# A change to a kernel

A Trainium2 kernel in Tile. Each change is traced through the code before it is run; then its result is given, and at the end why.

## The inputs

From the reference program:

~~~python
D_MODEL = 2048
BATCH = 1
SEQ = 512
DEPTH = 1
POOL_WINDOWS = (2, 4, 8, 16)
N_POOL_GROUPS = len(POOL_WINDOWS)
POOL_GROUP_WIDTH = D_MODEL // 8
POOL_WIDTH = N_POOL_GROUPS * POOL_GROUP_WIDTH
HEAD_DIM = 128
N_HEADS = D_MODEL // (2 * HEAD_DIM)
ATTN_WIDTH = N_HEADS * HEAD_DIM
Q_BLOCK = 128
N_BRANCHES = 2
BRANCH_WIDTH = POOL_WIDTH
IN_WIDTH = POOL_WIDTH + 3 * ATTN_WIDTH + N_HEADS
N_EXPERTS = 16
N_EXPERT_GROUPS = 4
EXPERTS_PER_GROUP = N_EXPERTS // N_EXPERT_GROUPS
TOP_K = 2
D_EXPERT = D_MODEL // 2
DISPATCH_BLOCK = 128
N_MOD = 6
EPS = 1e-6
kernel_name = "hybrid_pool_fox_grouped_moe_adaln"
_drawn_inputs = setup_inputs
def setup_inputs(seed: int = 0) -> dict:
    key = jax.random.key(seed)
    ks = jax.random.split(key, 20)
    nrm = jax.random.normal
    D = D_MODEL
    return {
        "x": nrm(ks[0], (BATCH, SEQ, D), jnp.float32),
        "c": nrm(ks[1], (BATCH, D), jnp.float32),
        "w_ada": nrm(ks[2], (DEPTH, D, N_MOD * D), jnp.float32) * (0.5 * D ** -0.5),
        "b_ada": 0.01 * nrm(ks[3], (DEPTH, N_MOD * D), jnp.float32),
        "norm_mix": 1.0 + 0.1 * nrm(ks[4], (DEPTH, D), jnp.float32),
        "norm_moe": 1.0 + 0.1 * nrm(ks[5], (DEPTH, D), jnp.float32),
        "w_in": nrm(ks[6], (DEPTH, D, IN_WIDTH), jnp.float32) * D ** -0.5,
        "b_forget": 3.0 + 0.5 * nrm(ks[7], (DEPTH, N_HEADS), jnp.float32),
        "w_pool": nrm(ks[8], (DEPTH, N_POOL_GROUPS, POOL_GROUP_WIDTH, POOL_GROUP_WIDTH), jnp.float32) * POOL_GROUP_WIDTH ** -0.5,
        "pool_scale": 1.0 + 0.1 * nrm(ks[9], (DEPTH, POOL_WIDTH), jnp.float32),
        "w_branch": nrm(ks[10], (DEPTH, N_BRANCHES, BRANCH_WIDTH, D), jnp.float32) * BRANCH_WIDTH ** -0.5,
        "w_gate": nrm(ks[11], (DEPTH, D, N_BRANCHES * D), jnp.float32) * D ** -0.5,
        "b_gate": 0.01 * nrm(ks[12], (DEPTH, N_BRANCHES * D), jnp.float32),
        "w_out": nrm(ks[13], (DEPTH, D, D), jnp.float32) * D ** -0.5,
        "w_router": nrm(ks[14], (D, N_EXPERTS), jnp.float32) * D ** -0.5,
        "b_router": 0.01 * nrm(ks[15], (N_EXPERTS,), jnp.float32),
        "w_exp_gate": nrm(ks[16], (DEPTH, N_EXPERTS, D, D_EXPERT), jnp.float32) * D ** -0.5,
        "w_exp_up": nrm(ks[17], (DEPTH, N_EXPERTS, D, D_EXPERT), jnp.float32) * D ** -0.5,
        "w_exp_down": nrm(ks[18], (DEPTH, N_EXPERTS, D_EXPERT, D), jnp.float32) * D_EXPERT ** -0.5,
        "norm_final": 1.0 + 0.1 * nrm(ks[19], (D,), jnp.float32),
    }
def setup_inputs(seed=0):
    import zlib
    import numpy as np
    out = dict(_drawn_inputs(seed))
    spreads = {}
    factors = {'b_ada': 2.71, 'b_gate': 46.703, 'pool_scale': 2.769}
    for name, (base, spread) in spreads.items():
        noise = np.random.default_rng([zlib.crc32(name.encode()), seed]).standard_normal(out[name].shape)
        drawn = base * np.exp(spread * noise) if base else spread * noise
        out[name] = __import__('jax').numpy.asarray(drawn.astype(out[name].dtype))
    for name, factor in factors.items():
        out[name] = (out[name] * factor).astype(out[name].dtype)
    return out
~~~

## The kernel

This version passes the check below. Parts that the changes do not touch are left out, as marked.

~~~python
import math
from contextlib import ExitStack
import concourse.bass as bass
import concourse.tile as tile
from concourse import mybir
from concourse._compat import with_exitstack
from concourse.masks import make_identity
F32 = mybir.dt.float32
F32R = mybir.dt.float32r
BF16 = mybir.dt.bfloat16
I32 = mybir.dt.int32
AF = mybir.ActivationFunctionType
ALU = mybir.AluOpType
AX = mybir.AxisListType
PSUM = bass.MemoryType.PSUM
P = 128
D = 2048
T = 512
NB = T // P
KD = D // P
H = 8
E = 16
FE = 1024
IN_W = 4104
MOD_W = 6 * D
EPS = 1e-6
BIG = 1e30
class Raw:
    def __init__(self, load, users):
# ... lines 30 to 36 stand in the diff
    waiting, late = [], []
    def products():
# ... lines 39 to 44 stand in the diff
        while nl < n:
            r = items[nl].raw
            if r is not None and r.tile is None:
                if held == bufs:
                    break
                r.tile = r.load()
                held += 1
            nl += 1
        if it.split:
            it.split()
        if it.raw is not None:
            it.raw.users -= 1
            held -= it.raw.users == 0
        if it.mm:
            waiting.append(it)
            if len(waiting) > split_ahead:
                products()
    while waiting:
        products()
    while late:
        late.pop(0)()
@with_exitstack
def trunk_kernel(ctx: ExitStack, tc: tile.TileContext, x, c, w_ada, b_ada, norm_mix, norm_moe, w_in,
                 b_forget, w_pool, pool_scale, w_branch, w_gate, b_gate, w_out, w_router, b_router,
                 w_exp_gate, w_exp_up, w_exp_down, norm_final, out, dbg=None):
    nc = tc.nc
    pe, act, dve, gp, sp = nc.tensor, nc.scalar, nc.vector, nc.gpsimd, nc.sync
    ctx.enter_context(tc.manual_schedule())
    x2d = x.rearrange("b t d -> (b t) d")
    out2d = out.rearrange("b t d -> (b t) d")
    wada = w_ada.rearrange("l k m -> (l k) m")
    win = w_in.rearrange("l k m -> (l k) m")
    wgate = w_gate.rearrange("l k m -> (l k) m")
    wout = w_out.rearrange("l k m -> (l k) m")
    zrows = tc.dram_tile([T, D], F32, name="zrows")
    acc = tc.dram_tile([T + P, D], F32, name="acc")
    modd = tc.dram_tile([2, KD, P], F32, name="modd")
    glob = ctx.enter_context(tc.tile_pool(name="glob", bufs=1, side="left"))
    ident = glob.tile([P, P], F32, name="ident")
    make_identity(nc, ident)
    ones = glob.tile([P, P], F32, name="ones")
    dve.memset(ones, 1.0)
    epst = glob.tile([P, 1], F32, name="epst")
    dve.memset(epst, EPS)
    vT = glob.tile([P, 88], F32, name="vT")
    bT = glob.tile([P, 96], F32, name="bT")
    modT = glob.tile([P, 96], F32, name="modT")
    cact = glob.tile([P, KD], F32, name="cact")
    aT = glob.tile([P, KD], F32, name="aT")
    aM = glob.tile([P, KD], F32, name="aM")
    rstd = glob.tile([P, NB], F32, name="rstd")
    ssq2 = glob.tile([P, NB * 8], F32, name="ssq2")
    wr = glob.tile([P, KD, E], F32, name="wr")
    act.dma_start(wr, w_router.rearrange("(k p) e -> p k e", p=P))
    cntw = glob.tile([P, 64], F32, name="cntw")
    gp.iota(cntw, pattern=[[0, 4], [1, 16]], base=1, channel_multiplier=0, allow_small_or_imprecise_dtypes=True)
    dve.reciprocal(cntw, cntw)
    for g in range(4):
        dve.tensor_scalar(cntw[:, g * 16:(g + 1) * 16], cntw[:, g * 16:(g + 1) * 16], float(2 << g), None,
                          op0=ALU.mult)
    brow = glob.tile([P, E], F32, name="brow")
    act.dma_start(brow, bass.AP(tensor=b_router.tensor, offset=b_router.offset, ap=[[0, P], [1, E]]))
    prio = glob.tile([P, E], F32, name="prio")
    gp.iota(prio, pattern=[[-1, E]], base=E, channel_multiplier=0, allow_small_or_imprecise_dtypes=True)
    tokid = glob.tile([P, NB], F32, name="tokid")
    gp.iota(tokid, pattern=[[P, NB]], base=0, channel_multiplier=1, allow_small_or_imprecise_dtypes=True)
    slot1 = glob.tile([P, P], F32, name="slot1")
    gp.iota(slot1, pattern=[[1, P]], base=1, channel_multiplier=0, allow_small_or_imprecise_dtypes=True)
    spare = glob.tile([P, 1], F32, name="spare")
    gp.iota(spare, pattern=[[0, 1]], base=T, channel_multiplier=1, allow_small_or_imprecise_dtypes=True)
    nspare = glob.tile([P, 1], F32, name="nspare")
    dve.tensor_scalar(nspare, spare, -1.0, None, op0=ALU.mult)
# ... lines 117 to 119 left out
    gp.memset(striu, 1.0)
    gp.affine_select(striu, striu, pattern=[[1, P]], compare_op=ALU.is_gt, fill=0.0, base=0, channel_multiplier=-1)
# ... lines 122 to 127 left out
    hpool = h_stack.enter_context(tc.tile_pool(name="hpool", bufs=1, side="left"))
    hh = hpool.tile([P, KD, T], F32R, name="hh")
    hl = hpool.tile([P, KD, T], F32R, name="hl")
    ring = {}
    def open_ring(name, raws, splits):
# ... lines 133 to 135 left out
        ring["pool"] = stack.enter_context(tc.tile_pool(name=name, bufs=1, side="left", reuse_waits="tile"))
# ... lines 137 to 139 left out
    psB = ps_stack.enter_context(tc.tile_pool(name="psB", bufs=1, space=PSUM))
    def pair(i):
        return psB.tile([P, 1024], F32, name=f"pp{i}", tag=f"pp{i}")
    def raw_tile():
        return ring["pool"].tile([P, 2048], F32, name="raw", tag="raw", bufs=ring["raws"])
    def split_tiles(raw, n):
# ... lines 146 to 148 left out
        dve.tensor_tensor(lo[:, :n], raw[:, :n], hi[:, :n].bitcast(F32), ALU.subtract)
# ... lines 150 to 155 left out
    apool = a_stack.enter_context(tc.tile_pool(name="apool", bufs=1, side="right"))
# ... lines 157 to 164 left out
    pv = pair(3)
# ... lines 166 to 171 left out
    xnT = apool.tile([P, KD, T], F32, name="xnT")
    sq = apool.tile([P, 1024], F32, name="sq")
    ssq = apool.tile([P, 2 * NB], F32, name="ssq")
    def newton_rstd(r, s, tmp):
        dve.tensor_scalar(s, s, 1.0 / D, EPS, op0=ALU.mult, op1=ALU.add)
# ... lines 177 to 180 left out
        dve.tensor_scalar(tmp, tmp, -0.5, 1.5, op0=ALU.mult, op1=ALU.add)
# ... lines 182 to 190 left out
    for b in range(NB):
        for hf in range(2):
            xh = xt[b][:, hf * 1024:(hf + 1) * 1024]
            dve.tensor_scalar(xh, xh, rstd[:, b:b + 1], None, op0=ALU.mult)
            pt = pair((2 * b + hf) % 3)
# ... lines 196 to 202 left out
    st = {}
    def ada_a_item(g, q):
# ... lines 205 to 212 left out
        raw = Raw(load, 1)
        def split():
# ... lines 215 to 218 left out
            for kk in range(4):
                k = 4 * q + kk
                s = cact[:, k:k + 1]
                if k >= KP:
                    adraw[k] = r[:, kk]
                    continue
                if k == 0 and g == 0:
                    dve.tensor_scalar(a, r[:, kk], s, None, op0=ALU.mult)
                elif k == 0:
                    act.activation(a, r[:, kk], AF.Copy, scale=s)
                else:
                    dve.scalar_tensor_tensor(a, r[:, kk], s, a, op0=ALU.mult, op1=ALU.add)
        return Item(raw, split, None)
    def ada_a_fin1(g):
        def split():
            if g == 0:
                st["accp"] = [pair(3)]
            misc = st["accp"][-1][:, 512:]
            a = adacc.pop(g)
            k0 = 2 * g
            for s in range(2):
                for kk in range(2):
                    i = 2 * s + kk
                    cols = slice(s * GW + kk * P, s * GW + (kk + 1) * P)
                    for k in range(KP, KD):
                        pe.matmul(misc[:, i:i + 1], lhsT=adraw[k][:, cols], rhs=cact[:, k:k + 1],
                                  start=k == KP, stop=False)
                    pe.matmul(misc[:, i:i + 1], lhsT=a[:, cols], rhs=ones[:, 0:1], start=False, stop=True)
# ... lines 247 to 249 left out
            dve.scalar_tensor_tensor(aT[:, k0:k0 + 2], scaleA[:, k0:k0 + 2], 1.0, nmixT[:, k0:k0 + 2],
                                     op0=ALU.add, op1=ALU.mult)
            for k in (k0, k0 + 1):
                h32[k] = apool.tile([P, T], F32, name="h32", tag="h32", bufs=2)
# ... lines 254 to 257 left out
        return Item(None, split, None)
    h32 = {}
    def ada_a_fin2(g):
        def split():
            for k in (2 * g, 2 * g + 1):
                dve.tensor_tensor(hl[:, k, :], h32.pop(k), hh[:, k, :].bitcast(F32), ALU.subtract)
        return Item(None, split, None)
    FIRST = [(0, 0), (1, 0), (0, 1), (1, 1), (0, 2), (1, 2), (0, 3)]
    def win_a_items(g):
# ... lines 267 to 273 left out
        raw = Raw(load, 2)
        def item(kk):
            k = 2 * g + kk
            cell = {}
            def split():
                cell["w"] = split_tiles(raw.tile[:, kk * 1024:(kk + 1) * 1024], 896)
            def mm():
                hi, lo = cell["w"]
                if k == 0:
                    st["accp"] = [pair(0), pair(1), pair(2)] + st["accp"]
                for i, (isk, h) in enumerate(FIRST):
                    o = st["accp"][i // 2][:, (i % 2) * 512:(i % 2) * 512 + 512]
                    w0 = isk * 512 + h * P
                    mm3(o, hi[:, w0:w0 + P], lo[:, w0:w0 + P], hh[:, k, :], hl[:, k, :], k == 0,
                        k == KD - 1)
            return [Item(raw, split), Item(None, mm)]
# ... lines 290 to 315 left out
    ampool = am_stack.enter_context(tc.tile_pool(name="ampool", bufs=1, side="right", reuse_waits="tile"))
    bh = ampool.tile([P, H, T], F32R, name="bh")
    bl = ampool.tile([P, H, T], F32R, name="bl")
    fpool = am_stack.enter_context(tc.tile_pool(name="fpool", bufs=1, side="right", reuse_waits="tile"))
    fa = fpool.tile([P, 8192], F32, name="fa")
    vt = fa[:, 0:4096].rearrange("p (b c) -> p b c", b=NB)
    prob = fa[:, 4096:5376]
    probT = fa[:, 5376:6656]
    lfa, lfb = fa[:, 6656:6688], fa[:, 6688:6720]
    bfrow = fa[:, 6720:6728]
    srow = fa[:, 6728:6744]
    triones = fa[:, 6784:7296]
    merged = fa.rearrange("p (n t) -> p n t", n=KD)
    UP = 16
    UW = T + UP
    fb = fpool.tile([P, 4 * 2 * UW], F32, name="fb")
    uall = fb.rearrange("p (g j t) -> p g j t", g=4, j=2)
    ft_stack = ctx.enter_context(ExitStack())
    ftpool = ft_stack.enter_context(tc.tile_pool(name="ftpool", bufs=1, side="left", reuse_waits="tile"))
    ft2 = ftpool.tile([40, T], F32R, name="ft2")
# ... lines 336 to 338 left out
    gp.memset(triones, 1.0)
    gp.affine_select(triones[:, 0:P], triones[:, 0:P], pattern=[[1, P]], compare_op=ALU.is_ge, fill=0.0,
                     base=0, channel_multiplier=-1)
    gp.memset(cmask, 0.0)
    gp.affine_select(cmask, cmask, pattern=[[-1, P]], compare_op=ALU.is_ge, fill=-BIG, base=0,
                     channel_multiplier=1)
    gp.memset(ft2.bitcast(F32), 0.0)
    gp.memset(nsel.bitcast(F32), 0.0)
    act.dma_start(bfrow, bass.AP(tensor=b_forget.tensor, offset=b_forget.offset, ap=[[0, P], [1, H]]))
    def mixer_consts():
        for p0 in (0, 32):
            act.activation(nsel[p0:p0 + H], ident[p0:p0 + H, p0:p0 + H, None].to_broadcast([H, H, P]),
                           AF.Copy, scale=-1.0)
        dve.tensor_copy(identb, ident)
    def qk_slot(h, isk):
        o = (2 * (h % 4) + isk) * T
        return fb[:, o:o + T]
    def put_qk(h, isk, ps):
        if isk:
            dve.tensor_copy(qk_slot(h, 1), ps)
        else:
            act.activation(qk_slot(h, 0), ps, AF.Copy, scale=1.0 / math.sqrt(P))
    rot = {"ids": [0, 1, 2, 3], "i": 0}
    def next_pair():
        i = rot["ids"][rot["i"] % len(rot["ids"])]
        rot["i"] += 1
        return pair(i)
    def pair_items(w, col0, mh, ml, post, nk=KD, take=None):
        items, cell = [], {}
        for q in range(nk // 8):
# ... lines 369 to 374 left out
            for hf in range(2):
                def split(raw=raw, hf=hf, q=q):
                    cell[q, hf] = split_tiles(raw.tile[:, hf * 1024:(hf + 1) * 1024], 1024)
                def mm(hf=hf, q=q):
# ... lines 379 to 382 left out
                    for j in range(2):
                        for kk in range(4):
                            k = q * 8 + hf * 4 + kk
                            ws = slice(kk * 256 + j * P, kk * 256 + (j + 1) * P)
                            mm3(ps[:, j * T:(j + 1) * T], hi[:, ws], lo[:, ws], mh[:, k, :], ml[:, k, :],
                                k == 0, k == nk - 1)
                items.append(Item(raw, split, mm))
        items[-1].after.append(lambda: post(cell["ps"]))
        return items
    def v_items():
        items = []
        for cg in range(3):
            cell = {}
            c0 = 3072 + 344 * cg
            for q in range(4):
# ... lines 398 to 403 left out
                for hf in range(2):
                    def split(raw=raw, hf=hf, q=q, cell=cell):
                        cell[q, hf] = split_tiles(raw.tile[:, hf * 688:(hf + 1) * 688], 688)
                    def mm(hf=hf, q=q, cell=cell, cg=cg):
# ... lines 408 to 410 left out
                        for b in range(NB):
                            o = cell["ps"][b // 2][:, (b % 2) * 512:(b % 2) * 512 + 344]
                            for kk in range(2):
                                k = q * 4 + hf * 2 + kk
                                ws = slice(kk * 344, (kk + 1) * 344)
                                sh, sl = hh[:, k, b * P:(b + 1) * P], hl[:, k, b * P:(b + 1) * P]
                                pe.matmul(o, lhsT=sh, rhs=hi[:, ws], start=k == 0, stop=False)
                                pe.matmul(o, lhsT=sh, rhs=lo[:, ws], start=False, stop=False)
                                pe.matmul(o, lhsT=sl, rhs=hi[:, ws], start=False, stop=k == KD - 1)
                    items.append(Item(raw, split, mm))
            def post(cell=cell, cg=cg):
                n = min(344, 1024 - 344 * cg)
                for b in range(NB):
                    o = cell["ps"][b // 2][:, (b % 2) * 512:(b % 2) * 512 + 344]
                    act.activation(vt[:, b, 344 * cg:344 * cg + n], o[:, :n], AF.Copy)
                    if cg == 2:
                        dve.tensor_add(lfa[:, b * H:(b + 1) * H], o[:, n:n + H], bfrow)
            items[-1].after.append(post)
        return items
    def forget():
        dve.tensor_scalar(lfb, lfa, -1.0, None, op0=ALU.mult)
        dve.tensor_tensor(lfb, lfa, lfb, ALU.min)
        act.activation(lfb, lfb, AF.Exp)
        act.activation(lfb, lfb, AF.Ln, bias=1.0)
        dve.scalar_tensor_tensor(lfb, lfa, 0.0, lfb, op0=ALU.min, op1=ALU.subtract)
    def forget_sum():
        ps = pair(3)
        f = ps[0:H, 512:1024]
        for b in range(NB):
            pe.matmul(f[:, b * P:], lhsT=lfb[:, b * H:(b + 1) * H], rhs=triones[:, 0:T - b * P],
                      start=b == 0, stop=b == NB - 1)
        act.activation(ft2[0:H, :], f, AF.Copy)
        dve.tensor_tensor(ft2[32:32 + H, :], f, ft2[0:H, :].bitcast(F32), ALU.subtract)
    POFF = [1152, 896, 512, 0]
    def att_scores(h):
        p2, p3 = pair(2), pair(3)
        at = [p2[:, 896:1024], p3[:, 0:256], p2[:, 512:896], p2[:, 0:512]]
        cell = att[h] = {"p2": p2, "p3": p3}
        q, k = qk_slot(h, 0), qk_slot(h, 1)
        for i in (3, 2, 1, 0):
            n = (i + 1) * P
            pe.matmul(at[i], lhsT=q[:, i * P:(i + 1) * P], rhs=k[:, 0:n], start=True, stop=False)
            pe.matmul(at[i], lhsT=nsel[:, h, :], rhs=ft2[:, 0:n], start=False, stop=False)
            pe.matmul(at[i][:, i * P:n], lhsT=identb, rhs=cmask, start=False, stop=True)
        for i in (3, 2, 1, 0):
            n = (i + 1) * P
            nm, sm = srow[:, i:i + 1], srow[:, 4 + i:5 + i]
            pr = prob[:, POFF[i]:POFF[i] + n]
            dve.tensor_reduce(nm, at[i], axis=AX.X, op=ALU.max, negate=True)
            act.activation(pr, at[i], AF.Exp, bias=nm, accum_out=sm)
        dve.reciprocal(srow[:, 8:12], srow[:, 4:8])
        for i in (3, 2, 1, 0):
            pr = prob[:, POFF[i]:POFF[i] + (i + 1) * P]
            dve.tensor_scalar(pr, pr, srow[:, 8 + i:9 + i], None, op0=ALU.mult)
    att = {}
    TOFF = [0, 512, 1024, 896]
    def att_turn(h):
        cell = att[h]
        for i in range(NB):
            for j in range(i + 1):
                o = TOFF[j] + (i - j) * P
                dst = cell["p2"][:, o:o + P] if o < 1024 else cell["p3"][:, o - 1024:o - 1024 + P]
                pe.transpose(dst, prob[:, POFF[i] + j * P:POFF[i] + (j + 1) * P], ident)
        act.activation(probT[:, 0:1024], cell["p2"], AF.Copy)
        dve.tensor_copy(probT[:, 1024:1280], cell["p3"][:, 0:256])
    def att_values(h):
        o = att.pop(h)["p3"][:, 512:1024]
        for j in range(NB):
            pe.matmul(o[:, j * P:], lhsT=vt[:, j, h * P:(h + 1) * P],
# ... lines 480 to 489 stand in the diff
        out_, cell = [], {}
        def load():
            r = raw_tile()
            sp.dma_start(r.rearrange("p (k c) -> p k c", c=P),
                         win[:, 2048 + 384:2048 + 512].rearrange("(k p) c -> p k c", p=P))
            return r
        raw = Raw(load, 2)
        for hf in range(2):
            def split(hf=hf):
                cell[hf] = split_tiles(raw.tile[:, hf * 1024:(hf + 1) * 1024], 1024)
            def mm(hf=hf):
                if hf == 0:
                    cell["ps"] = next_pair()
                hi, lo = cell[hf]
                for kk in range(8):
                    k = hf * 8 + kk
                    ws = slice(kk * P, (kk + 1) * P)
                    mm3(cell["ps"][:, 0:T], hi[:, ws], lo[:, ws], hh[:, k, :], hl[:, k, :], k == 0, k == KD - 1)
            out_.append(Item(raw, split, mm))
        out_[-1].after.append(lambda: put_qk(3, 1, cell["ps"][:, 0:T]))
        return out_
    def put_two(h, isk):
        def post(ps):
            for j in range(2):
                put_qk(h + j, isk, ps[:, j * T:(j + 1) * T])
        return post
    def put_u(g):
        def post(ps):
            dve.memset(uall[:, g, :, 0:UP], 0.0)
            act.activation(uall[:, g, :, UP:], ps.rearrange("p (j t) -> p j t", j=2), AF.Copy)
        return post
    main = k3_items()
    for h in (4, 6):
        for isk in range(2):
            main += pair_items(win, 1024 + 1024 * isk + h * P, hh, hl, put_two(h, isk))
    for g in range(4):
        main += pair_items(win, 256 * g, hh, hl, put_u(g))
    main[0].after.append(forget_sum)
    for h in range(H):
        main[4 * h + 1].after.insert(0, lambda h=h: att_scores(h))
        main[4 * h + 3].after.append(lambda h=h: att_turn(h))
        main[4 * h + 4].after.append(lambda h=h: att_values(h))
# ... lines 532 to 549 stand in the diff
            sp.dma_start(r.rearrange("p (q c) -> p q c", c=256),
                         w_pool.rearrange("l g (k p) c -> p (l g k) c", p=P))
            return r
# ... lines 553 to 565 stand in the diff
            return Item(raw, split)
        return [item(g) for g in range(4)]
    g_stack = ctx.enter_context(ExitStack())
    gp_ = {}
    def open_g():
        ft_stack.close()
        gp_["pool"] = g_stack.enter_context(tc.tile_pool(name="gpool", bufs=1, side="left", reuse_waits="tile"))
    def ada_b_items(vi, hf):
        cell, out_ = {}, []
        c0 = vi * D + hf * 1024
        for q in range(8):
            def load(q=q):
                r = raw_tile()
                sp.dma_start(r.rearrange("p (k c) -> p k c", k=2),
                             wada[q * 256:(q + 1) * 256, c0:c0 + 1024].rearrange("(k p) c -> p k c", p=P))
                return r
            raw = Raw(load, 1)
            def split(q=q, raw=raw):
                if q == 0:
                    cell["a"] = gp_["pool"].tile([P, 1024], F32, name="acc", tag="acc", bufs=2)
                for kk in range(2):
                    k = 2 * q + kk
                    r, s = raw.tile[:, kk * 1024:(kk + 1) * 1024], cact[:, k:k + 1]
                    if k == 0:
                        dve.tensor_scalar(cell["a"], r, s, None, op0=ALU.mult)
                    else:
                        dve.scalar_tensor_tensor(cell["a"], r, s, cell["a"], op0=ALU.mult, op1=ALU.add)
            out_.append(Item(raw, split))
        def fin1():
            cell["ps"] = ps = pair(3)
            for i in range(8):
                pe.matmul(ps[:, i:i + 1], lhsT=cell["a"][:, i * P:(i + 1) * P], rhs=ones[:, 0:1], start=True,
                          stop=True)
        def fin2():
            m = slice(vi * 16 + hf * 8, vi * 16 + hf * 8 + 8)
            dve.tensor_add(modT[:, m], cell["ps"][:, 0:8], bT[:, m])
            if vi == 4 and hf == 1:
                dve.scalar_tensor_tensor(aM, scaleM, 1.0, nmoeT, op0=ALU.add, op1=ALU.mult)
        return out_ + [Item(None, fin1), None, Item(None, fin2)]
    def mod_rows():
        ps = pair(3)
        rows = glob.tile([KD, 2, P], F32, name="modrows")
        pe.transpose(ps[0:KD, 0:P], shiftM, ident)
        pe.transpose(ps[0:KD, P:2 * P], gateM, ident)
        dve.tensor_copy(rows.rearrange("k s p -> k (s p)"), ps[0:KD, 0:2 * P])
        sp.dma_start(modd.rearrange("s k p -> k s p"), rows)
    def branch_items(br, p):
        cell = {}
        def gate_post(ps):
            cell["g"] = g = gp_["pool"].tile([P, 2 * T], F32, name="gS", tag="gS", bufs=2)
            for j in range(2):
                n = br * KD + 2 * p + j
                act.activation(g[:, j * T:(j + 1) * T], ps[:, j * T:(j + 1) * T], AF.Sigmoid,
                               bias=bgateT[:, n:n + 1])
        def y_post(ps):
            m, g = fa[:, p * 2 * T:(p + 1) * 2 * T], cell["g"]
            if br == 1:
                dve.tensor_mul(m, ps, g)
            else:
                dve.tensor_mul(g, ps, g)
                dve.tensor_add(m, m, g)
        return (pair_items(wgate, br * D + p * 256, hh, hl, gate_post),
                pair_items(w_branch[0, br], p * 256, bh, bl, y_post, nk=8))
    def split_merged(n):
        act.activation(hh[:, n, :], merged[:, n, :], AF.Copy)
        dve.tensor_tensor(hl[:, n, :], merged[:, n, :], hh[:, n, :].bitcast(F32), ALU.subtract)
    gates = []
# ... lines 633 to 647 stand in the diff
        for hf in range(2):
            side += ada_b_items(vi, hf)
    side.append(Item(None, mod_rows))
    main[33].after += [open_g, lambda: rot.update(ids=[0, 1], i=0)]
    items += main
# ... lines 653 to 659 stand in the diff
    c_stack = ctx.enter_context(ExitStack())
    b3_stack = ctx.enter_context(ExitStack())
    b3, c_ = {}, {}
    lg_pair = {}
    def open_b3():
        am_stack.close()
        g_stack.close()
        b3["pool"] = b3_stack.enter_context(tc.tile_pool(name="b3pool", bufs=1, side="left", reuse_waits="tile"))
        rot.update(ids=[0, 1], i=0)
        lg_pair["t"] = pair(3)
        c_["pool"] = c_stack.enter_context(tc.tile_pool(name="cpool", bufs=1, side="right", reuse_waits="tile"))
        c_["sh"] = c_["pool"].tile([P, D], F32, name="shrow")
        c_["gm"] = c_["pool"].tile([P, D], F32, name="gmrow")
# ... lines 673 to 688 stand in the diff
        cell = {}
        def x_load():
            cell["xr"] = xr = b3_tile("xr")
            sp.dma_start(xr.rearrange("p (b c) -> p b c", b=NB),
                         x2d[:, p * 256:(p + 1) * 256].rearrange("(b p) c -> p b c", p=P))
        def x_turn():
            ps, xr = pair(2), cell["xr"]
            for j in range(2):
                for b in range(NB):
                    pe.transpose(ps[:, j * T + b * P:j * T + (b + 1) * P],
                                 xr[:, b * 256 + j * P:b * 256 + (j + 1) * P], ident)
            cell["xT"] = xT = b3_tile("xT")
            act.activation(xT, ps, AF.Copy)
        def post(ps):
            cell["x2"], cell["z"] = x2, z = b3_tile("x2"), b3_tile("z")
            for j in range(2):
                n, js = 2 * p + j, slice(j * T, (j + 1) * T)
                dve.scalar_tensor_tensor(x2[:, js], ps[:, js], gateA[:, n:n + 1], cell["xT"][:, js],
                                         op0=ALU.mult, op1=ALU.add)
                act.activation(z[:, js], x2[:, js], AF.Copy, scale=aM[:, n:n + 1])
        def turn(src, ps):
            for b in range(NB):
                for j in range(2):
                    pe.transpose(ps[:, b * 256 + j * P:b * 256 + (j + 1) * P],
                                 src[:, j * T + b * P:j * T + (b + 1) * P], ident)
        def logits():
            lg = lg_pair["t"][:, 512:512 + NB * E]
            for j in range(2):
                k = 2 * p + j
                for b in range(NB):
                    pe.matmul(lg[:, b * E:(b + 1) * E], lhsT=cell["z"][:, j * T + b * P:j * T + (b + 1) * P],
                              rhs=wr[:, k, :], start=k == 0 and b == 0, stop=k == KD - 1,
                              skip_group_check=True)
        def z_turn():
            ps = pair(2)
            turn(cell["z"], ps)
            zt = b3_tile("tok")
            act.activation(zt, ps, AF.Copy)
            sp.dma_start(zrows[:, p * 256:(p + 1) * 256].rearrange("(b p) c -> p b c", p=P),
                         zt.rearrange("p (b c) -> p b c", b=NB))
        def x_out():
            ps = pair(2)
            turn(cell["x2"], ps)
            xt2 = b3_tile("tok")
            dve.tensor_copy(xt2, ps)
            for b in range(NB):
                act.activation(b3_tile("junk", 256), xt2[:, b * 256:(b + 1) * 256], AF.Square,
                               accum_out=ssq2[:, b * 8 + p:b * 8 + p + 1])
            sp.dma_start(acc[0:T, p * 256:(p + 1) * 256].rearrange("(b p) c -> p b c", p=P),
                         xt2.rearrange("p (b c) -> p b c", b=NB))
        it = pair_items(wout, p * 256, hh, hl, post)
        it[2].after.append(x_turn)
        return it, x_load, logits, z_turn, x_out
    outs = [out_items(p) for p in range(8)]
    b3_items = []
    for p in range(8):
        it = outs[p][0]
        if p == 0:
            gates[-1].after += [open_b3, outs[0][1]]
        else:
            it[0].after += [outs[p - 1][2], outs[p - 1][3]]
            it[1].after.append(outs[p - 1][4])
# ... lines 751 to 756 stand in the diff
    wd3 = w_exp_down.rearrange("l e f d -> (l e) f d")
    def craw_tile():
        return c_["pool"].tile([P, 2048], F32, name="craw", tag="craw", bufs=NCR)
    def csplit(raw):
        hi = c_["left"].tile([P, 2048], F32R, name="chi", tag="chi", bufs=LSC + 1)
        lo = c_["left"].tile([P, 2048], F32R, name="clo", tag="clo", bufs=LSC + 1)
        act.activation(hi, raw, AF.Copy)
        dve.tensor_tensor(lo, raw, hi.bitcast(F32), ALU.subtract)
        return hi, lo
    xs, gs, sets = {}, {}, {}
    def cset(e):
        return psC["pool"].tile([P, 2048], F32, name=f"set{e % 2}", tag=f"set{e % 2}")
    def rows3(ps, sh, sl, hi, lo, first, last):
        for n in range(4):
            pe.matmul(ps[:, n * 512:(n + 1) * 512], lhsT=sh, rhs=hi[:, n * 512:(n + 1) * 512], start=first,
                      stop=False)
        for n in range(4):
            pe.matmul(ps[:, n * 512:(n + 1) * 512], lhsT=sh, rhs=lo[:, n * 512:(n + 1) * 512], start=False,
                      stop=False)
        for n in range(4):
            pe.matmul(ps[:, n * 512:(n + 1) * 512], lhsT=sl, rhs=hi[:, n * 512:(n + 1) * 512], start=False,
                      stop=last)
    def gu_item(e, k):
        cell = {}
        def load():
            r = craw_tile()
            sp.dma_start(r[:, 0:FE], wg3[e, k * P:(k + 1) * P, :])
            sp.dma_start(r[:, FE:], wu3[e, k * P:(k + 1) * P, :])
            return r
        raw = Raw(load, 1)
        def split():
            cell["w"] = csplit(raw.tile)
        def mm():
            if k == 0:
                sets[e] = cset(e)
            xh, xl = xs[e]
            rows3(sets[e], xh[:, k, :], xl[:, k, :], *cell.pop("w"), k == 0, k == KD - 1)
        return Item(raw, split, mm)
    def d_item(e, k):
        cell = {}
        def load():
            r = craw_tile()
            sp.dma_start(r, wd3[e, k * P:(k + 1) * P, :])
            return r
        raw = Raw(load, 1)
        def split():
            cell["w"] = csplit(raw.tile)
        def mm():
            if k == 0:
                sets[e] = cset(e)
            gh, gl = gs[e]
            rows3(sets[e], gh[:, k, :], gl[:, k, :], *cell.pop("w"), k == 0, k == 7)
        return Item(raw, split, mm)
    def c_tile(name, shape, dt=F32, bufs=1):
        return c_["left"].tile(shape, dt, name=name, tag=name, bufs=bufs)
    def gather(e):
        g = xs[e] = c_tile("G", [P, D])
        if e < 1:
            gp.memset(g, 0.0)
        gp.indirect_dma_start(out=g, out_offset=None, in_=zrows[:],
                              in_offset=bass.IndirectOffsetOnAxis(ap=r_["dest"][:, e:e + 1], axis=0),
                              bounds_check=T - 1, oob_is_err=False)
    def prep_rows(e):
        hr = c_tile("hrow", [P, D])
        dve.scalar_tensor_tensor(hr, xs[e], r_["rs"][:, e:e + 1], c_["sh"], op0=ALU.mult, op1=ALU.add)
        xs[e] = hr
    def prep_turn(e):
        ps, hr = cset(e), xs[e]
        for k in range(KD):
            pe.transpose(ps[:, k * P:(k + 1) * P], hr[:, k * P:(k + 1) * P], ident)
        xh = c_tile("xh", [P, KD, P], F32R, 2)
        xl = c_tile("xl", [P, KD, P], F32R, 2)
        xs[e] = (xh, xl)
        fh, fl = xh.rearrange("p k s -> p (k s)"), xl.rearrange("p k s -> p (k s)")
        for q in range(4):
            qs = slice(q * 512, (q + 1) * 512)
            act.activation(fh[:, qs], ps[:, qs], AF.Copy)
            dve.tensor_tensor(fl[:, qs], ps[:, qs], fh[:, qs].bitcast(F32), ALU.subtract)
# ... lines 835 to 841 left out
    def glu_turn(e):
        ps, g = cset(e), gs[e]
# ... lines 844 to 848 left out
        for q in range(2):
            qs = slice(q * 512, (q + 1) * 512)
            act.activation(fh[:, qs], ps[:, qs], AF.Copy)
            dve.tensor_tensor(fl[:, qs], ps[:, qs], fh[:, qs].bitcast(F32), ALU.subtract)
    def put_out(e):
        y = c_tile("y", [P, D])
        dve.scalar_tensor_tensor(y, sets[e], r_["w"][:, e:e + 1], c_["gm"], op0=ALU.mult, op1=ALU.mult)
        gp.indirect_dma_start(out=acc[:], out_offset=bass.IndirectOffsetOnAxis(ap=r_["dest"][:, e:e + 1], axis=0),
                              in_=y, in_offset=None, compute_op=ALU.add)
    r_, psC = {}, {}
    gu = {e: [gu_item(e, k) for k in range(KD)] for e in range(E)}
    dn = {e: [d_item(e, k) for k in range(8)] for e in range(E)}
    c_items = gu[0][:]
    for e in range(E):
        nxt = gu.get(e + 1, [])
        c_items += nxt[:LEAD] + dn[e] + nxt[LEAD:]
        gu[e][15].after.append(lambda e=e: glu(e))
        (nxt[LEAD - 2] if nxt else gu[e][15]).after.append(lambda e=e: glu_turn(e))
        dn[e][7].after.append(lambda e=e: put_out(e))
        if e + 1 < E:
            gu[e][LEAD].after.append(lambda e=e: gather(e + 1))
            gu[e][7].after.append(lambda e=e: prep_rows(e + 1))
            gu[e][9].after.append(lambda e=e: prep_turn(e + 1))
    def prefetch(it):
        it.raw.tile = it.raw.load()
    for i in range(NCR):
        b3_items[3 + 4 * i].after.append(lambda i=i: prefetch(c_items[i]))
    items += b3_items
    run_items(items, RB, LSB)
# ... lines 878 to 885 left out
    kept = ctx.enter_context(tc.tile_pool(name="kept", bufs=1, side="left", reuse_waits="tile"))
    cl_stack = ctx.enter_context(ExitStack())
    c_["left"] = cl_stack.enter_context(tc.tile_pool(name="cleft", bufs=1, side="left", reuse_waits="tile"))
    rt_stack = ctx.enter_context(ExitStack())
    rt = rt_stack.enter_context(tc.tile_pool(name="rt", bufs=1, side="left", reuse_waits="tile"))
# ... lines 891 to 895 left out
    def over(t, n):
        return t[:, :, None].to_broadcast([P, t.shape[1], n])
# ... lines 898 to 901 left out
    for b in range(NB):
        bs = slice(b * E, (b + 1) * E)
        dve.scalar_tensor_tensor(lg[:, bs], lg_pair["t"][:, 512 + b * E:512 + (b + 1) * E], rs2[:, b:b + 1], cst,
                                 op0=ALU.mult, op1=ALU.add)
    m4 = rtile("m4", NB)
    dve.tensor_reduce(m4, b_e(lg), axis=AX.X, op=ALU.max)
    dve.tensor_tensor(b_e(lg), b_e(lg), over(m4, E), ALU.subtract)
# ... lines 909 to 912 left out
    dve.tensor_tensor(b_e(pr), b_e(pr), over(t4, E), ALU.mult)
    sel = rtile("sel")
    dve.tensor_tensor(b_e(sel), b_e(pr), brow[:, None, :].to_broadcast([P, NB, E]), ALU.add)
    hi2, lo2 = rtile("hi2", 32), rtile("lo2", 32)
    sv = sel.rearrange("p (g e) -> p g e", e=4)
    hv, lv = hi2.rearrange("p (g e) -> p g e", e=2), lo2.rearrange("p (g e) -> p g e", e=2)
    dve.tensor_tensor(hv, sv[:, :, 0:2], sv[:, :, 2:4], ALU.max)
    dve.tensor_tensor(lv, sv[:, :, 0:2], sv[:, :, 2:4], ALU.min)
    g1, g2 = rtile("g1", 16), rtile("g2", 16)
    dve.tensor_tensor(g2, hv[:, :, 0], hv[:, :, 1], ALU.min)
    dve.tensor_tensor(g1, lv[:, :, 0], lv[:, :, 1], ALU.max)
# ... lines 924 to 926 left out
    def first_best(out_, val, n, prio):
# ... lines 928 to 930 left out
        dve.tensor_tensor(o3, o3, prio[:, None, 0:n].to_broadcast([P, NB, n]), ALU.mult)
# ... lines 932 to 934 left out
    dve.tensor_scalar(g2, g2, -1.0, BIG, op0=ALU.add, op1=ALU.mult)
# ... lines 936 to 938 left out
    dve.scalar_tensor_tensor(sel, o1, -2.0 * BIG, sel, op0=ALU.mult, op1=ALU.add)
# ... lines 940 to 948 left out
    dve.tensor_tensor(vv[:, :, :, 3], b_e(pr), over(t4, E), ALU.mult)
# ... lines 950 to 952 left out
    pp = pair(0)
# ... lines 954 to 958 left out
    dve.scalar_tensor_tensor(posm, pp[:, 0:NBE], 1.0, o1, op0=ALU.add, op1=ALU.mult)
# ... lines 960 to 964 left out
    def tables(e0, n):
        ps = pair(1)
# ... lines 967 to 973 left out
        dve.scalar_tensor_tensor(desf[:, es], tab[:, es, 1], nspare, tab[:, es, 0], op0=ALU.mult, op1=ALU.add)
# ... lines 975 to 983 left out
    dve.tensor_copy(mb3.rearrange("p (b j e) -> p b j e", b=NB, j=3)[:, :, :, 0:E],
                    b_e(mb)[:, :, None, :].to_broadcast([P, NB, 3, E]))
    eid, thr = rtile("eid", P), rtile("thr", P)
    gp.iota(eid, pattern=[[0, P]], base=0, channel_multiplier=1, allow_small_or_imprecise_dtypes=True)
# ... lines 988 to 992 left out
    po = pair(2)
# ... lines 994 to 1000 left out
    dve.scalar_tensor_tensor(place[0:NR], po[0:NR, 512:513], 1.0, full[0:NR], op0=ALU.add, op1=ALU.mult)
    dve.tensor_scalar(oh8[0:NR], slot1[0:NR, 0:8], place[0:NR], None, op0=ALU.is_equal)
    pl = pair(0)
    pe.matmul(pl[:, 0:8], lhsT=eid[0:NR], rhs=oh8[0:NR], start=True, stop=True)
    pe.matmul(pl[:, 8:16], lhsT=thr[0:NR], rhs=oh8[0:NR], start=True, stop=True)
    pe.matmul(pl[:, 16:17], lhsT=ones[0:NR], rhs=full[0:NR], start=True, stop=True)
# ... lines 1007 to 1019 left out
    ov_pool = ov_stack.enter_context(tc.tile_pool(name="ov", bufs=1, side="left", reuse_waits="tile"))
    n_more = nc.values_load(morei[0:1, 16:17], min_val=0, max_val=7)
    with tc.For_i(0, n_more, 1) as i:
# ... lines 1023 to 1028 left out
        dve.tensor_scalar(place4, place4, first, None, op0=ALU.subtract)
        ps = cset(0)
# ... lines 1031 to 1036 left out
        dve.scalar_tensor_tensor(df, tb[:, 1:2], nspare, tb[:, 0:1], op0=ALU.mult, op1=ALU.add)
# ... lines 1038 to 1040 left out
        gp.memset(row, 0.0)
        gp.indirect_dma_start(out=row, out_offset=None, in_=zrows[:], in_offset=idx, bounds_check=T - 1,
                              oob_is_err=False)
        dve.scalar_tensor_tensor(row, row, tb[:, 2:3], c_["sh"], op0=ALU.mult, op1=ALU.add)
        def parts(src, n):
            hi, lo = ov_tile(f"hi{n}", [P, n], F32R), ov_tile(f"lo{n}", [P, n], F32R)
            act.activation(hi, src, AF.Copy)
            dve.tensor_tensor(lo, src, hi.bitcast(F32), ALU.subtract)
            return hi, lo
        def turned(src, n):
            ps = cset(1)
            for k in range(n // P):
                pe.transpose(ps[:, k * P:(k + 1) * P], src[:, k * P:(k + 1) * P], ident)
# ... lines 1054 to 1056 left out
        def weights(srcs):
            raw = ov_tile("raw", [P, 2048])
# ... lines 1059 to 1062 left out
            dve.tensor_tensor(lo, raw, hi.bitcast(F32), ALU.subtract)
            return hi, lo
        xh, xl = parts(turned(row, D), D)
        ps = cset(0)
        for k in range(KD):
            ks = slice(k * P, (k + 1) * P)
            rows3(ps, xh[:, ks], xl[:, ks], *weights([(0, wg3[bass.ds(e, 1), ks, :]), (FE, wu3[bass.ds(e, 1), ks, :])]),
                  k == 0, k == KD - 1)
# ... lines 1071 to 1074 left out
        ps = cset(0)
# ... lines 1076 to 1078 left out
        dve.scalar_tensor_tensor(row, ps, tb[:, 3:4], c_["gm"], op0=ALU.mult, op1=ALU.mult)
        gp.indirect_dma_start(out=acc[:], out_offset=idx, in_=row, in_offset=None, compute_op=ALU.add)
    ov_stack.close()
    c_stack.close()
    fin = ctx.enter_context(tc.tile_pool(name="fin", bufs=1, side="left", reuse_waits="tile"))
    nf = fin.tile([P, D], F32, name="nf")
    sp.dma_start(nf, bass.AP(tensor=norm_final.tensor, offset=norm_final.offset, ap=[[0, P], [1, D]]))
    for b in range(NB):
        t = fin.tile([P, D], F32, name="t", tag="t", bufs=NB)
        sp.dma_start(t, acc[b * P:(b + 1) * P, :])
# ... lines 1089 to 1092 left out
        dve.scalar_tensor_tensor(t, t, r1, nf, op0=ALU.mult, op1=ALU.mult)
# ... lines 1094 to 1097 left out
_OUTS = [((1, T, D), "float32")]
def kernel(**inputs):
# ... lines 1100 to 1104 left out
    for name in _INS:
        a = _np.ascontiguousarray(inputs[name])
        arrays[f"in_{name}_dram"] = a
        args.append(nc.dram_tensor(f"in_{name}_dram", a.shape, mybir.dt.from_np(a.dtype),
                                   kind="ExternalInput").ap())
    for i, (shape, dtype) in enumerate(_OUTS):
        dt = mybir.dt.from_np(_np.dtype(dtype))
        args.append(nc.dram_tensor(f"out_{i}_dram", shape, dt, kind="ExternalOutput").ap())
# ... lines 1113 to 1116 left out
~~~

## The check

Each version is built for the chip and then run in the instruction-level simulator with its race detector on. The run must end, and the outputs must be finite and agree with the reference within bounds. A version can fail by a data race, a semaphore race, a deadlock, NaN or inf, wrong values, a read of memory that it has not written, or a refusal by the build. The simulator fills memory that was never written with NaN and refuses most reads of bytes that still belong to an earlier tile. Tile gives a tile its slot at its first write; tiles of one tag take their slots in the order in which the code first writes them, while other ready work may be reordered; a deadlock over slots is found when the kernel is built.

## Change 1, to the kernel above

~~~diff
--- before.py
+++ after.py
@@ -30,7 +30,7 @@
         self.load, self.users, self.tile = load, users, None
 class Item:
     def __init__(self, raw=None, split=None, mm=None):
-        self.raw, self.split, self.mm, self.after = raw, split, mm, []
+        self.raw, self.split, self.mm, self.before, self.after = raw, split, mm, [], []
 def run_items(items, bufs, split_ahead, held=0):
     n = len(items)
     nl = 0
@@ -39,6 +39,8 @@
         while late:
             late.pop(0)()
         it = waiting.pop(0)
+        for f in it.before:
+            f()
         it.mm()
         late.extend(it.after)
     for it in items:
@@ -480,10 +482,14 @@
                       rhs=probT[:, TOFF[j]:TOFF[j] + T - j * P], start=j == 0, stop=j == NB - 1)
         act.activation(bh[:, h, :], o, AF.Copy)
         dve.tensor_tensor(bl[:, h, :], o, bh[:, h, :].bitcast(F32), ALU.subtract)
-    for i, (isk, h) in enumerate(FIRST):
-        put_qk(h, isk, st["accp"][i // 2][:, (i % 2) * 512:(i % 2) * 512 + 512])
-    mixer_consts()
+    def put_first(pairs):
+        for i, (isk, h) in enumerate(FIRST):
+            if i // 2 in pairs:
+                put_qk(h, isk, st["accp"][i // 2][:, (i % 2) * 512:(i % 2) * 512 + 512])
     items = v_items()
+    items[0].before.append(lambda: put_first((0, 1)))
+    items[1].before.append(lambda: put_first((2, 3)))
+    items[3].after.append(mixer_consts)
     items[-1].after.append(forget)
     items[-1].after.append(lambda: rot.update(ids=[0, 1], i=0))
     def k3_items():
@@ -532,18 +538,21 @@
     def pool_windows(g):
         w = 2 << g
         u = uall[:, g]
-        src = u
-        for lv in range(g + 1):
+        def scratch(lv):
+            o = 6080 + (lv % 2) * 2 * UW
+            return fa[:, o:o + 2 * UW].rearrange("p (j t) -> p j t", j=2)
+        def double(lv):
             sh = 1 << lv
-            o = 6080 + (lv % 2) * 2 * UW
-            dst = fa[:, o:o + 2 * UW].rearrange("p (j t) -> p j t", j=2)
             lo = 2 * sh - 1
+            src, dst = scratch(lv - 1) if lv else u, scratch(lv)
             dve.tensor_add(dst[:, :, lo:], src[:, :, lo:], src[:, :, lo - sh:UW - sh])
-            src = dst
-        dve.tensor_mul(src[:, :, UP:UP + w], src[:, :, UP:UP + w],
-                       cntw[:, None, g * 16:g * 16 + w].to_broadcast([P, 2, w]))
-        dve.scalar_tensor_tensor(u[:, :, UP:], src[:, :, UP:], 1.0 / w, u[:, :, UP:], op0=ALU.mult,
-                                 op1=ALU.subtract)
+        def mean():
+            src = scratch(g)
+            dve.tensor_mul(src[:, :, UP:UP + w], src[:, :, UP:UP + w],
+                           cntw[:, None, g * 16:g * 16 + w].to_broadcast([P, 2, w]))
+            dve.scalar_tensor_tensor(u[:, :, UP:], src[:, :, UP:], 1.0 / w, u[:, :, UP:], op0=ALU.mult,
+                                     op1=ALU.subtract)
+        return [lambda lv=lv: double(lv) for lv in range(g + 1)] + [mean]
     def pool_items():
         def load():
             r = raw_tile()
@@ -553,13 +562,14 @@
         raw = Raw(load, 4)
         def item(g):
             def split():
-                ps = pair(2)
+                ps = pair(2 + g % 2)
                 wp = raw.tile.rearrange("p (g k c) -> p g k c", g=4, k=2)
                 for j in range(2):
+                    for k in range(2):
+                        pe.matmul(ps[:, j * T:(j + 1) * T], lhsT=wp[:, g, k, j * P:(j + 1) * P],
+                                  rhs=uall[:, g, k, UP:], start=k == 0, stop=k == 1)
+                for j in range(2):
                     o, n = ps[:, j * T:(j + 1) * T], 2 * g + j
-                    for k in range(2):
-                        pe.matmul(o, lhsT=wp[:, g, k, j * P:(j + 1) * P], rhs=uall[:, g, k, UP:],
-                                  start=k == 0, stop=k == 1)
                     act.activation(bh[:, n, :], o, AF.Copy, scale=pscT[:, n:n + 1])
                     dve.scalar_tensor_tensor(bl[:, n, :], o, pscT[:, n:n + 1], bh[:, n, :].bitcast(F32),
                                              op0=ALU.mult, op1=ALU.subtract)
@@ -633,15 +643,16 @@
     for br in (1, 0):
         for p in range(8):
             gi, yi = branch_items(br, p)
-            if br == 1 and p == 0:
-                for g in range(4):
-                    gi[g].after.append(lambda g=g: pool_windows(g))
+            if br == 1 and p < 4:
+                for it, f in zip(gi + yi, pool_windows(p)):
+                    it.after.append(f)
             if br == 0 and p == 0:
+                pool_at = len(gates)
                 gi = [i for two in zip(gi, pool_items()) for i in two]
             if br == 0 and p == 7:
-                for n in range(14):
-                    gi[-1].after.append(lambda n=n: split_merged(n))
-                yi[-1].after += [lambda: split_merged(14), lambda: split_merged(15)]
+                for n in range(KD):
+                    it = gi[-1] if n < 5 else yi[0] if n < 10 else yi[1]
+                    it.after.append(lambda n=n: split_merged(n))
             gates += gi + yi
     side = []
     for vi in (2, 4, 3, 5):
@@ -653,7 +664,9 @@
     ns = 0
     for i, it in enumerate(gates):
         items.append(it)
-        while ns < len(side) and ns < i * len(side) / (len(gates) - 8):
+        if pool_at <= i < pool_at + 7:
+            continue
+        while ns < len(side) and (ns < i * len(side) / (len(gates) - 8) or i == pool_at - 1 and side[ns - 1] is None):
             if side[ns] is not None:
                 items.append(side[ns])
             ns += 1
@@ -673,16 +686,19 @@
         for i, n in enumerate(("sh", "gm")):
             m = modd[i:i + 1].rearrange("s k p -> s (k p)")
             sp.dma_start(c_[n], m.to_broadcast([P, D]))
+        z = b3["pool"].tile([P, 256], F32, name="zero")
+        gp.memset(z, 0.0)
+        act.dma_start(acc[T:T + P, :].rearrange("p (r c) -> p r c", c=256),
+                      z[:, None, :].to_broadcast([P, 8, 256]))
+    def shift_logits():
         w3 = b3["pool"].tile([P, KD, E], F32, name="wshift")
         dve.tensor_tensor(w3, wr, shiftM[:, :, None].to_broadcast([P, KD, E]), ALU.mult)
         wsum = b3["pool"].tile([P, E], F32, name="wsum")
         dve.tensor_reduce(wsum, w3.rearrange("p k e -> p e k"), axis=AX.X, op=ALU.add)
-        pe.matmul(lg_pair["t"][:, 0:E], lhsT=ones, rhs=wsum, start=True, stop=True)
+        b3["wsum"] = wsum
+    def shift_sum():
+        pe.matmul(lg_pair["t"][:, 0:E], lhsT=ones, rhs=b3["wsum"], start=True, stop=True)
         dve.tensor_copy(cst, lg_pair["t"][:, 0:E])
-        z = b3["pool"].tile([P, 256], F32, name="zero")
-        gp.memset(z, 0.0)
-        act.dma_start(acc[T:T + P, :].rearrange("p (r c) -> p r c", c=256),
-                      z[:, None, :].to_broadcast([P, 8, 256]))
     def b3_tile(name, n=1024):
         return b3["pool"].tile([P, n], F32, name=name, tag=name, bufs=1)
     def out_items(p):
@@ -751,6 +767,8 @@
         if p < 7:
             it[3].after.insert(0, outs[p + 1][1])
         b3_items += it
+    b3_items[0].after.append(shift_logits)
+    b3_items[2].after.append(shift_sum)
     NCR, LSC, LEAD = 7, 2, 3
     wg3 = w_exp_gate.rearrange("l e k f -> (l e) k f")
     wu3 = w_exp_up.rearrange("l e k f -> (l e) k f")
~~~

### Trace

1. Hunks, in the diff's order.
 - `Item` gains a list `before`, and `products()` calls it ahead of `it.mm()`.
 - The seven `put_qk` evacuations move into `put_first`, called before the matmuls of v items 0 and 1. They touch pp0 to pp3 and `fb`. `mixer_consts` moves behind v item 3 (`nsel`, `identb`).
 - `pool_windows` becomes a list of closures over `fa[:, 6080:8192]`.
 - Pool items use `pair(2 + g % 2)`, so pp3 becomes new there, and their matmuls precede the evacuations.
 - The window closures are spread over branch 1, p 0 to 3. `split_merged` is regrouped. `pool_at` is recorded.
 - Side items are withheld around the pool items.
 - The shift logits leave `open_b3` and run after b3 items 0 and 2. The zero rows stay.

2. `before`: is any item with a `before` lacking `mm`? `products()` pops only from `waiting`, which takes items under `if it.mm`. Items 0 and 1 of `v_items` are `Item(raw, split, mm)`, so both lists run. Every `Item` is built through `__init__`, so the attribute always exists.

3. `put_first`: can a new pp tile be written before the old one is read? `accp` is `[pair(0), pair(1), pair(2)]` plus the old pair(3). Pairs 0 and 1 hold FIRST entries 0 to 3, and pairs 2 and 3 hold entries 4 to 6. Each v group indexes `cell["ps"][b // 2]`, so it uses two pairs. The line making them (408 to 410) is left out; `rot` starts at ids 0 to 3 with `i` = 0, and `next_pair()` would give pp0 and pp1 to group 0, pp2 and pp3 to group 1 and pp0 and pp1 to group 2. Group 0's first mm comes after `put_first((0, 1))`. Group 1 starts at item 8, long after item 1's `put_first((2, 3))`. The printed lines give no overtaking.

4. Readers of those results. `fb` slots are first read by `att_scores(0)` at `main[1].after`, after all 24 v items. `nsel` and `identb` are written from item 3's late list, also earlier. `nsel` was zeroed by `gp.memset` beforehand, and Tile tracks that write-after-write. The 0.0 fill therefore still precedes the two activations.

5. The window arithmetic, g = 3. Level 0: sh 1, lo 1, u to the slot at 6080. Level 1: sh 2, lo 3, reads columns from 1, which level 0 wrote, and goes to the slot at 7136. Level 2: lo 7, reads from 3, back to 6080. Level 3: lo 15, reads from 7, to 7136. `mean` reads `scratch(3)`, which is 7136, from column 16. For g = 0, `double(0)` fills 6080 and `mean` reads `scratch(0)`. The end is 7136 + 1056 = 8192, the edge of `fa`. No unwritten column is read.

6. Does anything else use 6080 to 8192 while the windows run? `probT`, `lfb`, `srow` and `triones` lie there, but their last use, `att_values(7)`, is at `main[32].after`, before the gates. `y_post` for branch 1 writes `fa[p*1024:(p+1)*1024]`, so it reaches 6080 first at p = 5 (5120 to 6144). `zip(gi + yi, pool_windows(p))` puts at most 5 closures on 6 items, and the last, for p = 3, sits on `yi[0]`. The merge comes after. `put_u(3)`, on `main[33]`, also precedes the first window.

7. Pool items overwrite `bh` and `bl`: is the last branch 1 matmul emitted by then? The side item at gates[1] needs `gp_["pool"]`, opened by `main[33].after`; a split-ahead of 2 would leave it unopened, so the passing code needs `LSB` at most 1. With 1, processing gates[48] pops `yi[1]` of p = 7 before pool 0's split at gates[49]. The order of matmul-bearing items is unchanged.

8. pp3 is the sharp place: `fin1` writes a pair(3) tile that `fin2` reads later, and a pool item in between would claim the only slot. Side length is 4·2·11 + 1 = 89; gates number 96 + 4 = 100; `pool_at` = 48. At i = 47 the bound is 47·89/92 = 45.47, so `ns` ends at 46. `side[45]` is load 1 of group 4, and group 3's `fin2` is index 43, already emitted. The extra `or` clause finds no None.

9. Pool items sit at gates 49, 51, 53, 55. `continue` covers 48 to 54. At i = 55 pool 3 is appended first, then the side goes to `ns` = 54: loads 46 to 51, `fin1` at 52, None at 53. `fin2`, index 54, follows at i = 56 (bound 54.17). Pool 1 and pool 3, the pp3 users, both precede that `fin1`. The pairing holds. `mod_rows`, index 88, comes at i = 91, before `lg_pair` takes pp3 after gates[99].

10. The burst of six loads at i = 55: can the raw ring stick? `run_items` stops loading when `held == bufs`, and loads strictly in item order, each released by its user's split. The pool raw, with 4 users, is done at gates[55]. Nothing waits on a later load.

11. Pool matmuls: `ps[:, j*T:(j+1)*T]` is one 2 KiB bank for each j. The Trainium skill's PSUM page says the start clear covers only the bank holding the output, so j = 1's start leaves j = 0's sum. The evacuations read one bank each after both groups stop. `bl` still subtracts the `bh` just written.

12. `split_merged`: n below 5 follows `gi[-1]` of p = 7, the last reader of `hh` as gate operand. n 0 to 13 need `y_post` up to p = 6, whose late call runs before then. n 14 and 15 follow `y_post(7)`, first in `yi[1].after`. `open_b3`, which closes the pool of `fa`, is appended to the same list later, and `late.pop(0)` keeps that order. All sixteen splits precede the first `wout` matmul because `products()` drains `late` first.

13. Shift logits: `shift_logits` runs after b3 item 0, `shift_sum` after item 2, so `b3["wsum"]` exists. `lg_pair["t"][:, 0:E]` is the first bank of pp3, while `logits()` writes from column 512, the second. Its start clear therefore leaves the logits alone. `cst` is read only after `run_items`. `shiftM` was complete at `mod_rows`. The `b3` tiles keep their names and sizes, so space does not grow.

14. Weighing: no fault was found. The riskiest new access is the pool items' write of pair(3) between side `fin1` and `fin2`; it is closed by `if pool_at <= i < pool_at + 7` with the counts of steps 8 and 9. What stays open is the unseen v-group pair line. The forecast is a pass.

Verdict before the run: it passes the check (chance of passing: 90 in 100).

### Result

The version passed the check.

## Why change 1 passed

A near version deadlocked:

~~~text
DeadlockException: Deadlock detected!
Tile pp3_5007 (needed by I-5008, InstMatmult from kernel.py::569) is waiting for a slot of tag 'pp3' (without tag= or offset=, a tile's tag is its name) of pool 'psB' (bufs=1); all of that tag's slots are held by pp3_4998.
Tile raw_5016 (needed by I-5017, InstDMACopy from kernel.py::373) is waiting for a slot of tag 'raw' (without tag= or offset=, a tile's tag is its name) of pool 'ringB' (bufs=3); all of that tag's slots are held by raw_4827, raw_4966, raw_4996.
If the tiles on a line above must be live at the same time, raise bufs= for their tag or give some of them another tag.
  line 1128, in kernel: with tile.TileContext(nc) as tc:
~~~

From that version to this one:

~~~diff
--- before.py
+++ after.py
@@ -648,4 +648,5 @@
                     it.after.append(f)
             if br == 0 and p == 0:
+                pool_at = len(gates)
                 gi = [i for two in zip(gi, pool_items()) for i in two]
             if br == 0 and p == 7:
@@ -664,5 +665,7 @@
     for i, it in enumerate(gates):
         items.append(it)
-        while ns < len(side) and ns < i * len(side) / (len(gates) - 8):
+        if pool_at <= i < pool_at + 7:
+            continue
+        while ns < len(side) and (ns < i * len(side) / (len(gates) - 8) or i == pool_at - 1 and side[ns - 1] is None):
             if side[ns] is not None:
                 items.append(side[ns])
~~~

The easiest place to break is pp3. `fin1` puts its sums in `pair(3)` and only `fin2` reads them, while pools 1 and 3 now ask for the same tag through `pair(2 + g % 2)`. Psum pool `psB` has `bufs=1`, so a pool item emitted between the two asks for a slot that is released only by a reader standing later in the order.

Counts: 100 gates, 89 side entries, `pool_at` 48, pool items at gates 49, 51, 53 and 55. Without the guard, the bound at i = 54 is 54·89/92 = 52.24, so `side[52]`, the `fin1` of the fifth group, is emitted after gates[54]. Pool 3 at gates[55] comes next, and `fin2` (`side[54]`) only at i = 56. The near version's message fits: pp3_5007, needed by a matmul, waits on pp3_4998, likely pool 3 and that `fin1`. The raw tile it also lists is likely a consequence.

Here `if pool_at <= i < pool_at + 7` withholds side items for i = 48 to 54. `side[46]` to `side[53]` follow pool 3 at i = 55, and `fin2` follows gates[56]. The `or` clause adds nothing: at i = 47 `side[45]` is a load. The rule comes from the code and the message.

On a chip. No chip run of this version is shown, and a pass in the simulator leaves that open.

The trace in hindsight. The forecast was right. Steps 8 and 9 decided it: they named the `fin1` to `fin2` lifetime on pp3 and placed pool 3 before `fin1`; 45.47, 46, 54 and 54.17 recount correctly. 

Step 3 rested on the left-out lines that make the v-group pairs, and step 7 inferred the left-out `LSB` from when `gp_["pool"]` opens. The pass settles both for the simulator: no fault was found in the v-group pairs or in the pool items' overwriting of `bh`. Step 10's doubt about the raw ring is settled too, since the build found no deadlock. The trace did not count the unguarded schedule, which the near version shows.

To carry over. When an item interleaved by a running ratio starts to use a `bufs=1` PSUM tag, count the emitted order and check that no new user of the tag lands between another user's write and its later read.
